# A change to a kernel

A Trainium2 kernel in Tile. Each change is traced through the code before it is run; then its result is given, and at the end why.

## The inputs

From the reference program:

~~~python
D_MODEL = 1024
BATCH = 1
SEQ = 256
DEPTH = 2
N_A_LAYERS = DEPTH // 2
N_B_LAYERS = DEPTH - N_A_LAYERS
N_SUBLAYERS = 3
GLA_HEADS = 4
GLA_DK = D_MODEL // 2 // GLA_HEADS
GLA_DV = D_MODEL // GLA_HEADS
GLA_GATE_RANK = 16
GLA_TAU = 16.0
GLA_CHUNK = 64
MLA_HEADS = 8
QK_NOPE = 128
QK_ROPE = 64
V_HEAD = 128
KV_LORA = 256
Q_LORA = 384
ROPE_THETA = 10000.0
Q_BLOCK = 128
D_FF = 2816
EPS = 1e-6
MAX_POS_OFFSET = 1024
kernel_name = 'gla_mla_yoco_hybrid'
_drawn_inputs = setup_inputs
def setup_inputs(seed: int = 0) -> dict:
    key = jax.random.key(seed)
    ks = jax.random.split(key, 24)
    D = D_MODEL
    f32 = jnp.float32
    def w(k, shape, fan_in):
        return jax.random.normal(k, shape, f32) * fan_in ** -0.5
    def gain(k, shape):
        return 1.0 + 0.1 * jax.random.normal(k, shape, f32)
    def bias(k, shape):
        return 0.01 * jax.random.normal(k, shape, f32)
    gla_in_cols = 2 * GLA_HEADS * GLA_DK + 2 * GLA_HEADS * GLA_DV + GLA_GATE_RANK
    offsets = jax.random.randint(ks[2], (BATCH, 1), 0, MAX_POS_OFFSET, dtype=jnp.int32)
    return {
        'x': jax.random.normal(ks[0], (BATCH, SEQ, D), f32),
        'c': jax.random.normal(ks[1], (BATCH, D), f32),
        'positions': offsets + jnp.arange(SEQ, dtype=jnp.int32)[None, :],
        'cond_w': w(ks[3], (DEPTH, D, 3 * N_SUBLAYERS * D), D),
        'cond_b': bias(ks[4], (DEPTH, 3 * N_SUBLAYERS * D)),
        'norm_g': gain(ks[5], (DEPTH, N_SUBLAYERS, 2, D)),
        'ffn_w_gu': w(ks[6], (DEPTH, 2, D, 2 * D_FF), D),
        'ffn_w_down': w(ks[7], (DEPTH, 2, D_FF, D), D_FF),
        'gla_w_in': w(ks[8], (N_A_LAYERS, D, gla_in_cols), D),
        'gla_w_gate_up': w(ks[9], (N_A_LAYERS, GLA_GATE_RANK, GLA_HEADS * GLA_DK), GLA_GATE_RANK),
        'gla_b_gate': 0.1 * jax.random.normal(ks[10], (N_A_LAYERS, GLA_HEADS * GLA_DK), f32),
        'gla_g_out': gain(ks[11], (N_A_LAYERS, GLA_DV)),
        'gla_w_out': w(ks[12], (N_A_LAYERS, GLA_HEADS * GLA_DV, D), GLA_HEADS * GLA_DV),
        'kv_g_in': gain(ks[13], (D,)),
        'kv_cond_w': w(ks[14], (D, 2 * D), D),
        'kv_cond_b': bias(ks[15], (2 * D,)),
        'mla_w_kv_a': w(ks[16], (D, KV_LORA + QK_ROPE), D),
        'mla_g_kv': gain(ks[17], (KV_LORA,)),
        'mla_w_kv_b': w(ks[18], (KV_LORA, MLA_HEADS * (QK_NOPE + V_HEAD)), KV_LORA),
        'mla_w_dq': w(ks[19], (N_B_LAYERS, D, Q_LORA), D),
        'mla_g_q': gain(ks[20], (N_B_LAYERS, Q_LORA)),
        'mla_w_uq': w(ks[21], (N_B_LAYERS, Q_LORA, MLA_HEADS * (QK_NOPE + QK_ROPE)), Q_LORA),
        'mla_w_out': w(ks[22], (N_B_LAYERS, MLA_HEADS * V_HEAD, D), MLA_HEADS * V_HEAD),
    }
def setup_inputs(seed=0):
    import zlib
    import numpy as np
    out = dict(_drawn_inputs(seed))
    spreads = {}
    factors = {'kv_cond_b': 8.0, 'mla_g_q': 4.422}
    for name, (base, spread) in spreads.items():
        noise = np.random.default_rng([zlib.crc32(name.encode()), seed]).standard_normal(out[name].shape)
        drawn = base * np.exp(spread * noise) if base else spread * noise
        out[name] = __import__('jax').numpy.asarray(drawn.astype(out[name].dtype))
    for name, factor in factors.items():
        out[name] = (out[name] * factor).astype(out[name].dtype)
    return out
~~~

## The kernel

This version passes the check below. Parts that the changes do not touch are left out, as marked.

~~~python
from contextlib import ExitStack
import heapq
import numpy as np
import concourse.bass as bass
import concourse.tile as tile
from concourse import mybir
from concourse._compat import with_exitstack
F32 = mybir.dt.float32
F32R = mybir.dt.float32r
BF16 = mybir.dt.bfloat16
U8 = mybir.dt.uint8
I32 = mybir.dt.int32
AF = mybir.ActivationFunctionType
ALU = mybir.AluOpType
AX = mybir.AxisListType
P = 128
D = 1024
KT = D // P
NFF = 11
EPS = 1e-6
NEG = -3.0e38
TAU = 16.0
FFN, GLA, MLA = 0, 1, 2
SUBS = [(0, 0, FFN), (0, 1, GLA), (0, 2, FFN), (1, 0, FFN), (1, 1, MLA), (1, 2, FFN)]
LAGS = [10.2799, 7.2443, 9.4799, 6.9606, 4.9599, -4.7389]
CAPS = [32, 28, 26, 31, 30, 31]
CHAIN = -2.2125
SPLIT = [-2.0349, 10.708, -3.7217, -4.1519, 3.4987, -4.2215]
LOAD = 4.1553
SPANS = [74.4236, 65.0, 142.1562, 97.1863, 50.9282, 86.2791]
COND = 18.33
KV_SHIFT = 12.14
AT_ONCE = -1000.0
OPENING = -940.0
PATIENCE = 0.405
NW, NRAW, NCRAW = 34, 4, 4
class Op:
    __slots__ = ("idx", "eng", "fn", "cost", "preds", "succ", "left", "ready", "key", "tiles", "first",
                 "start", "end", "cap", "urgent", "prev", "table", "banks")
class Order:
    LATENCY = {
        "dma": {"scalar": 2.0, "vector": 5.0, "tensor": 1.0},
        "tensor": {"tensor": 0.0, "scalar": 0.2, "vector": 0.2},
        "scalar": {"tensor": 0.27, "scalar": 0.15, "vector": 0.145},
        "vector": {"tensor": 0.256, "scalar": 0.17, "vector": 0.13, "gpsimd": 0.2},
        "gpsimd": {"vector": 0.06},
        "loads": {"vector": 3.0},
    }
    TABLE = {AF.Exp: 1, AF.Ln: 2, AF.Silu: 3, AF.Sin: 4}
    WRITES = ("out", "accum_out", "ap", "dst")
    def __init__(self, tc):
        self.tc, self.nc = tc, tc.nc
        self.ops = []
        self.h = 0
        self.pos = [0.0, 0.0]
        self.off = None
        self.at = None
        self.shift = 0.0
        self.sub = 0
        self.task = None
        self.cap = None
        self.along = self.queue = None
        self.last = {}
        self.hist = {}
        self.tags = {}
        self.tile_tag = {}
        self.tile_ops = {}
    def tile(self, pool, shape, dt, name, tag, bufs):
        t = pool.tile(list(shape), dt, name=name, tag=tag, bufs=bufs)
        self.tags[tag] = bufs
        self.tile_tag[t.tensor.name] = tag
        return t
    class Engine:
        def __init__(self, order, name):
            self.order, self.name = order, name
        def __getattr__(self, method):
            return lambda *args, **kw: self.order.note(self.name, method, args, kw)
    def engine(self, name):
        return Order.Engine(self, name)
    @staticmethod
    def region(ap):
        dims = list(ap.ap)
        step = dims[0][0]
        lo = ap.offset % step if step else ap.offset
        hi = lo + sum(s * (n - 1) for s, n in dims[1:] if s > 0) + 1
        p0 = ap.offset // step if step else 0
        if str(ap.space).endswith(bass.MemoryType.PSUM):
            lo, hi = lo // 512 * 512, -(-hi // 512) * 512
        return p0, p0 + dims[0][1], lo, hi
    def cost(self, eng, method, outs, ins, kw):
        o = outs[0]
        n = 1
        for d in o.shape[1:]:
            n *= d
        psum = any(str(i.space).endswith(bass.MemoryType.PSUM) for i in ins)
        if method == "dma_start":
            src = kw["in_"]
            return max(0.1, n * o.shape[0] * 4 / 360e3)
        if eng == "tensor":
            if method == "transpose":
                return 0.109
            if ins[0].dtype == F32R:
                return n / 2400.0 + 0.003 if n >= 256 else 0.213
            return max(n, 64) * 4 / 2400.0 + 0.005
        if eng == "scalar":
            ptr = sum(1 for k in ("scale", "bias") if isinstance(kw.get(k), bass.AP))
            return 0.833e-3 * n + (0.05 if psum else 0.092) + 0.093 * ptr + (0.09 if "accum_out" in kw else 0.0)
        if eng == "gpsimd":
            return (0.464 + 0.165 * (n - 1)) if kw.get("op") == ALU.pow else 0.05 + 1e-3 * n
        ptr = 0.06 if any(isinstance(kw.get(k), bass.AP) for k in ("scalar", "scalar1", "scalar2")) \
            and (method == "tensor_scalar" or not psum) and method != "tensor_tensor_reduce" else 0.0
        if method in ("tensor_copy", "tensor_scalar", "memset") and not psum \
                and not str(o.space).endswith(bass.MemoryType.PSUM) and n > 1:
            return 0.521e-3 * n + 0.068 + ptr
        if method == "tensor_reduce":
            n = 1
            for d in ins[0].shape[1:]:
                n *= d
        if psum and method in ("tensor_reduce", "tensor_tensor", "copy_predicated"):
            return 1.042e-3 * n + 0.068
        return 1.042e-3 * n + ptr + (0.125 if psum else 0.068) + (0.07 if method == "tensor_tensor_reduce" else 0.0)
    def note(self, eng, method, args, kw):
        nc = self.nc
        names = {"matmul": ("out", "lhsT", "rhs"), "memset": ("ap", "constant")}.get(method, ("out", "in_"))
        kw = dict(zip(names, args), **kw)
        outs = [v for k, v in kw.items() if k in self.WRITES and isinstance(v, bass.AP)]
        ins = [v for k, v in kw.items() if k not in self.WRITES and isinstance(v, bass.AP)]
        op = Op()
        op.idx = len(self.ops)
        op.eng = {"sync": "dma", "gpsimd": "loads"}[eng] if method == "dma_start" else eng
        op.fn = lambda: getattr(getattr(nc, eng), method)(**kw)
        op.table = self.TABLE.get(kw.get("func")) if eng == "scalar" else None
        op.cost = self.cost(eng, method, outs, ins, kw)
        h = self.h
        if self.at is not None:
            op.key = self.at
        else:
            op.key = self.pos[h] + LAGS[self.sub] * h + self.shift
            if eng == "tensor":
                self.pos[h] += op.cost
        if self.off is not None:
            op.key += self.off
        elif op.eng in ("dma", "loads"):
            op.key += LOAD
        elif eng != "tensor":
            op.key += CHAIN
        op.urgent = self.off is None or self.off == AT_ONCE
        op.cap = self.cap
        op.preds, op.tiles, op.first, op.prev, op.banks = {}, [], [], None, set()
        seen = set()
        for aps, write in ((ins, False), (outs, True)):
            for ap in aps:
                if str(ap.space).endswith(bass.MemoryType.DRAM):
                    continue
                name = ap.tensor.name
                r = self.region(ap)
                if eng != "tensor" and str(ap.space).endswith(bass.MemoryType.PSUM):
                    op.banks.update((name, b) for b in range(r[2], r[3], 512))
                hist = self.hist.setdefault(name, [])
                keep = []
                for e in hist:
                    (q, qr, qw) = e
                    if qr[0] < r[1] and r[0] < qr[1] and qr[2] < r[3] and r[2] < qr[3] and q is not op:
                        if write or qw:
                            op.preds[q.idx] = q
                        if write and r[0] <= qr[0] and qr[1] <= r[1] and r[2] <= qr[2] and qr[3] <= r[3]:
                            continue
                    keep.append(e)
                keep.append((op, r, write))
                self.hist[name] = keep
                if name in self.tile_tag and name not in seen:
                    seen.add(name)
                    if name not in self.tile_ops:
                        self.tile_ops[name] = 0
                        op.first.append(name)
                    self.tile_ops[name] += 1
                    op.tiles.append(name)
        if self.along is not None:
            self.tile_ops[self.along] = 0
            op.first.append(self.along)
        if method == "memset" and outs[0].tensor.name in self.tile_tag and self.ops:
            q = self.ops[-1]
            op.preds[q.idx] = q
        if self.queue is not None:
            q = self.last.get(self.queue)
            if q is not None:
                op.preds.setdefault(q.idx, q)
                op.prev = q
            self.last[self.queue] = op
        op.succ = []
        for q in op.preds.values():
            q.succ.append(op)
        op.left = len(op.preds)
        op.ready = 0.0
        self.ops.append(op)
    @staticmethod
    def latency(a, b):
        if b.eng in ("dma", "loads"):
            return 1.25
        if a.eng == "dma" and a.key < OPENING:
            return 1.0
        return Order.LATENCY[a.eng].get(b.eng, 0.2)
    def issue(self):
        engines = ("tensor", "scalar", "vector", "gpsimd", "dma", "loads")
        free = dict.fromkeys(engines, 0.0)
        pending = {e: [] for e in engines}
        avail = {e: [] for e in engines}
        slots = {t: [0.0] * n for t, n in self.tags.items()}
        wait = {t: [] for t in self.tags}
        left = dict(self.tile_ops)
        last = dict.fromkeys(left, 0.0)
        for op in self.ops:
            if op.left == 0:
                heapq.heappush(pending[op.eng], (0.0, op.key, op.idx, op))
        order = []
        table = None
        bank = {}
        while True:
            best = None
            for e in engines:
# ... lines 221 to 224 left out
                else:
                    continue
                if best is None or t < best[0]:
                    best = (t, e)
            if best is None:
                break
            t, e = best
            while pending[e] and pending[e][0][0] <= t + 1e-9:
                _, k, i, op = heapq.heappop(pending[e])
                heapq.heappush(avail[e], (k, i, op))
            if not avail[e]:
                continue
            free[e] = t
# ... lines 238 to 240 left out
            for n in op.first:
                tag = self.tile_tag[n]
                need[tag] = need.get(tag, 0) + 1
            for tag, c in need.items():
                s = slots[tag]
                c += max(0, self.tags[tag] - op.cap) if op.cap is not None and tag == "w" else 0
                if len(s) < c:
                    blocked = (tag, None)
# ... lines 249 to 252 left out
            if blocked:
                if blocked[1] is None:
                    wait[blocked[0]].append(op)
                else:
                    heapq.heappush(pending[e], (blocked[1], k, i, op))
                continue
            after = 0.0
            for b in op.banks:
                q = bank.get(b)
                if q is not None and q.eng != e:
                    after = max(after, q.end + self.latency(q, op))
            if after > t + 1e-9:
                heapq.heappush(pending[e], (after, k, i, op))
                continue
            if op.cost > 0.5 and not op.urgent:
                soon = [p for p in pending[e] if p[3].urgent and p[0] <= t + PATIENCE]
                if soon:
                    heapq.heappush(avail[e], (k, i, op))
# ... lines 271 to 273 left out
            for n in op.first:
                slots[self.tile_tag[n]].pop(0)
            if op.table is not None and op.table != table:
                table, t = op.table, t + 1.28
            op.start, op.end = t, t + op.cost
            free[e] = op.end
            for b in op.banks:
                bank[b] = op
            order.append(op)
            for n in op.tiles:
                left[n] -= 1
                tag = self.tile_tag[n]
                first = 1.25 if tag in ("raw", "craw") else 0.27
                last[n] = max(last[n], op.end + (2.0 if e == "dma" else first))
                if left[n] == 0:
                    tag = self.tile_tag[n]
                    slots[tag].append(last[n])
                    slots[tag].sort()
                    for w in wait[tag]:
                        heapq.heappush(pending[w.eng], (max(w.ready, last[n]), w.key, w.idx, w))
                    wait[tag] = []
            for q in op.succ:
                q.left -= 1
                q.ready = max(q.ready, op.end + (0.0 if q.prev is op else self.latency(op, q)))
                if q.left == 0:
                    heapq.heappush(pending[q.eng], (q.ready, q.key, q.idx, q))
        if len(order) != len(self.ops):
            stuck = {t: len(w) for t, w in wait.items() if w}
            raise RuntimeError(f"no order: {len(order)} of {len(self.ops)} issued, waiting {stuck} at {t:.1f}")
        order.sort(key=lambda o: (o.start, o.idx))
        place = {o.idx: i for i, o in enumerate(order)}
        assert all(place[i] < place[o.idx] for o in order for i in o.preds)
        self.end = max(o.end for o in order)
        prev = {}
        for op in order:
            ins = op.fn().ins
            for tag in {self.tile_tag[n] for n in op.first}:
                if tag in prev and prev[tag].engine != ins.engine:
                    self.tc.add_manual_dep(
# ... lines 313 to 316 left out
class Pair:
    def __init__(self, banks):
        self.banks = banks
    def __getitem__(self, at):
        rows, cols = at
        n = cols.start // 512
        return self.banks[n][rows, cols.start - 512 * n:cols.stop - 512 * n]
def _cody_waite():
    two_pi = 2.0 * np.pi
    parts, rest = [], two_pi
    for _ in range(3):
        m, e = np.frexp(rest)
        part = np.ldexp(np.floor(m * 256.0) / 256.0, e)
        parts.append(float(np.float32(part)))
        rest -= part
    parts.append(float(np.float32(rest)))
    return parts
@with_exitstack
def trunk_kernel(ctx: ExitStack, tc: tile.TileContext, a: dict, out: bass.AP):
    order = Order(tc)
    class nc:
        vector, scalar, tensor = order.engine("vector"), order.engine("scalar"), order.engine("tensor")
        gpsimd, sync = order.engine("gpsimd"), order.engine("sync")
    PSUM = bass.MemoryType.PSUM
    const = ctx.enter_context(tc.tile_pool(name="const", bufs=1))
    pool = ctx.enter_context(tc.tile_pool(name="pool", bufs=1))
    small = ctx.enter_context(tc.tile_pool(name="small", bufs=8))
    psum = ctx.enter_context(tc.tile_pool(name="psum", bufs=2, space=PSUM))
    def wtile(name, dt=F32, shape=(P, 1024)):
        return order.tile(pool, shape, dt, name, "w", NW)
    def raw_tile(tag="raw", bufs=NRAW):
        return order.tile(pool, [P, 1024], F32, tag, tag, bufs)
    def yt():
        return Pair([order.tile(psum, [P, 512], F32, "y", f"y{order.h}", 2) for _ in range(2)])
    def ut():
        return order.tile(psum, [P, 512], F32, "u", f"u{order.h}", 1)
    def tt():
        return order.tile(psum, [P, 512], F32, "t", f"t{order.h}", 1)
    def st(n=8, name="st"):
        return order.tile(small, [P, n], F32, name, f"s{n}", 12)
    warm = const.tile([P, 8], F32, name="warm")
    nc.vector.memset(warm, 0.0)
    nc.scalar.activation(out=warm, in_=warm, func=AF.Silu)
    order.at = -2000.0
    x_sb = [const.tile([P, D], F32, name=f"x{h}") for h in range(2)]
    cact = const.tile([P, D], F32, name="cact")
    crow = const.tile([8, P], F32, name="crow")
    nc.sync.dma_start(out=crow, in_=a["c"].rearrange("o (k p) -> (o k) p", k=8))
    nc.sync.dma_start(out=x_sb[0], in_=a["x"][0])
    NCOL = a["cols"].shape[1]
    cols = const.tile([P, NCOL], F32, name="cols")
    for o, n in ((0, 24), (144, 16)):
        nc.gpsimd.dma_start(out=cols[:, o:o + n], in_=a["cols"][:, o:o + n])
    order.at = -900.0
    for o, n in ((24, 120), (160, NCOL - 160)):
        nc.sync.dma_start(out=cols[:, o:o + n], in_=a["cols"][:, o:o + n])
    order.at = None
    for o in [72 * l + 24 * b + 8 for l in range(2) for b in range(3)] + [248]:
        nc.vector.tensor_scalar(out=cols[:, o:o + 8], in0=cols[:, o:o + 8], scalar1=1.0, scalar2=None, op0=ALU.add)
    C_CB, C_NG, C_KB, C_KG, C_GO, C_GQ, C_GKV = 0, 144, 240, 256, 264, 266, 269
    ident = const.tile([P, P], F32, name="ident")
    nc.gpsimd.memset(ident, 1.0)
    nc.gpsimd.affine_select(out=ident, in_=ident, pattern=[[-1, P]], compare_op=ALU.is_equal,
                            fill=0.0, base=0, channel_multiplier=1)
    junks = [const.tile([P, D], BF16, name=f"junk{i}") for i in range(2)]
    mhalf = const.tile([P, 8], F32, name="mhalf")
    nc.gpsimd.memset(mhalf, -0.5)
    epsilon = const.tile([P, 1], F32, name="epsilon")
    nc.vector.memset(epsilon, EPS)
    def busy(t, n):
        for i in range(n):
            nc.tensor.matmul(t[:, i % 4 * P:(i % 4 + 1) * P], ident, ident, start=True, stop=True)
    t = tt()
    busy(t, 6)
    nc.tensor.transpose(out=t[:, 0:8], in_=crow, identity=ident[0:8, 0:8])
    ccol = const.tile([P, 8], F32, name="ccol")
    nc.scalar.activation(out=ccol, in_=t[:, 0:8], func=AF.Silu)
    for b in range(2):
        t = tt() if b == 0 else ut()
        for i in range(4):
            c = 4 * b + i
            nc.tensor.transpose(out=t[:, i * P:(i + 1) * P], in_=ccol[:, c:c + 1].broadcast_to([P, P]), identity=ident)
        nc.scalar.copy(out=cact[:, b * 512:(b + 1) * 512], in_=t)
    busy(yt().banks[0], 5)
    L = {}
    def late_constants():
        tril = L["tril"] = const.tile([P, P], F32, name="tril")
        after = L["after"] = const.tile([P, P], F32, name="after")
        ind = L["ind"] = const.tile([P, 2], F32, name="ind")
        nc.gpsimd.memset(tril, 1.0)
        nc.gpsimd.affine_select(out=tril, in_=tril, pattern=[[1, P]], compare_op=ALU.is_ge,
                                fill=0.0, base=0, channel_multiplier=-1)
        nc.gpsimd.memset(tril[0:64, 64:128], 0.0)
        nc.gpsimd.memset(after, 1.0)
        nc.gpsimd.affine_select(out=after, in_=after, pattern=[[-1, P]], compare_op=ALU.is_gt,
                                fill=0.0, base=0, channel_multiplier=1)
        nc.gpsimd.memset(after[64:128, 0:64], 0.0)
        nc.gpsimd.memset(ind, 0.0)
        nc.gpsimd.memset(ind[0:64, 0:1], 1.0)
        nc.gpsimd.memset(ind[64:128, 1:2], 1.0)
        for name, m in (("tril_r", tril), ("after_r", after)):
            L[name] = const.tile([P, P], F32R, name=name)
            nc.vector.tensor_copy(out=L[name], in_=m)
        keep = L["keep"] = const.tile([P, 4, P], U8, name="keep")
        for h in range(4):
            nc.vector.tensor_copy(out=keep[:, h, :], in_=tril)
        causal = L["causal"] = const.tile([P, P], F32, name="causal")
        nc.gpsimd.memset(causal, 0.0)
        nc.gpsimd.affine_select(out=causal, in_=causal, pattern=[[-1, P]], compare_op=ALU.is_ge,
                                fill=NEG, base=0, channel_multiplier=1)
        wgate = L["wgate"] = const.tile([P, 512], F32, name="wgate")
        nc.gpsimd.memset(wgate, 0.0)
        nc.sync.dma_start(out=wgate[0:17, :], in_=a["gate_w"])
    cos_sb, sin_sb = [], []
    def rope_tables():
        invf = const.tile([P, 32], F32, name="invf")
        nc.sync.dma_start(out=invf, in_=a["inv_freq"].to_broadcast([P, 32]))
        c1, c2, c3, c4 = _cody_waite()
        magic = 12582912.0
        big = 4096.0
        for h in range(2):
            pi = st(1, "posi").bitcast(I32)
            nc.sync.dma_start(out=pi, in_=a["pos"][h])
            pf = st(1, "posf")
            nc.vector.tensor_copy(out=pf, in_=pi)
            r = const.tile([P, 32], F32, name=f"rot{h}")
            nc.vector.tensor_scalar(out=r, in0=invf, scalar1=pf, scalar2=None, op0=ALU.mult)
            k = const.tile([P, 32], F32, name=f"rotk{h}")
            for mul in (big, 1.0):
                nc.vector.tensor_scalar(out=k, in0=r, scalar1=float(1.0 / (2.0 * np.pi * mul)),
                                        scalar2=magic, op0=ALU.mult, op1=ALU.add)
                nc.vector.tensor_scalar(out=k, in0=k, scalar1=magic, scalar2=None, op0=ALU.subtract)
                for cc in (c1, c2, c3, c4):
                    nc.vector.scalar_tensor_tensor(out=r, in0=k, scalar=-cc * mul, in1=r,
                                                   op0=ALU.mult, op1=ALU.add)
            pi_f = float(np.nextafter(np.float32(np.pi), np.float32(0)))
            nc.vector.tensor_scalar(out=r, in0=r, scalar1=pi_f, scalar2=-pi_f, op0=ALU.min, op1=ALU.max)
            sn = const.tile([P, 32], F32, name=f"sin{h}")
            cs = const.tile([P, 32], F32, name=f"cos{h}")
            nc.scalar.activation(out=sn, in_=r, func=AF.Sin)
            nc.scalar.activation(out=k, in_=r, func=AF.Abs)
            nc.vector.tensor_scalar(out=k, in0=k, scalar1=-1.0, scalar2=float(np.pi / 2),
                                    op0=ALU.mult, op1=ALU.add)
            nc.scalar.activation(out=cs, in_=k, func=AF.Sin)
            cos_sb.append(cs)
            sin_sb.append(sn)
    cache = {}
    def split(src, width, name):
        hi = wtile(f"{name}h", F32R, (P, width))
        lo = wtile(f"{name}l", F32R, (P, width))
        order.off, order.cap = SPLIT[order.sub], CAPS[order.sub]
        order.along, order.queue = lo.tensor.name, "split"
        nc.scalar.copy(out=hi, in_=src)
        order.along = order.queue = None
        nc.vector.tensor_tensor(out=lo, in0=src, in1=hi, op=ALU.subtract)
        order.off = order.cap = None
        return hi, lo
    def weights(key, src, widths):
        if key not in cache:
            got = []
            for t, w in enumerate(widths):
                raw = raw_tile()
                order.queue = "load"
                nc.sync.dma_start(out=raw[:, :w], in_=src[t])
                order.queue = None
                got.append(split(raw[:, :w], w, "w"))
            cache[key] = got
        return cache.pop(key) if order.h else cache[key]
    def mm3(dst, xh, xl, wh, wl, first, last):
        nc.tensor.matmul(dst, xh, wh, start=first, stop=False)
        nc.tensor.matmul(dst, xh, wl, start=False, stop=False)
        nc.tensor.matmul(dst, xl, wh, start=False, stop=last)
    mods = {}
    ready = {}
    def cond_pair(key, src, dests, first=None):
        if key not in mods:
            mods[key] = const.tile([P, 16 if key == "kv" else 24], F32, name=f"mods_{key}")
        for t, (dc, bc) in enumerate(dests):
            v = raw_tile("craw", NCRAW)
            was = order.at
            if first is not None:
                order.at = first + t
            nc.sync.dma_start(out=v, in_=src[t])
            order.at = was
            nc.vector.tensor_tensor_reduce(out=v, in0=v, in1=cact, scale=1.0, scalar=cols[:, bc:bc + 1],
                                           op0=ALU.mult, op1=ALU.add, accum_out=mods[key][:, dc:dc + 1])
    def times_gain(key, j, n, g):
        m = mods[key][:, 8 + j:8 + j + n]
        nc.vector.tensor_tensor(out=m, in0=m, in1=cols[:, g + j:g + j + n], op=ALU.mult)
    def cond_ss(s):
        layer, sub, _ = SUBS[s]
        o = C_CB + layer * 72 + sub * 24
        g = C_NG + (layer * 3 + sub) * 16
        for j in range(8):
            yield lambda j=j: cond_pair(s, a["cond"][layer, sub * 12 + j], [(j, o + j), (8 + j, o + 8 + j)])
        def fin():
            times_gain(s, 0, 8, g)
            ready[("ss", s)] = (mods[s][:, 8:16], mods[s][:, 0:8])
        yield fin
    def cond_kv():
        for j in range(8):
            yield lambda j=j: cond_pair("kv", a["kv_cond"][j], [(j, C_KB + j), (8 + j, C_KB + 8 + j)])
        def fin():
            times_gain("kv", 0, 8, C_KG)
            ready["kv"] = (mods["kv"][:, 8:16], mods["kv"][:, 0:8])
        yield fin
# ... lines 523 to 545 left out
    def conditioning(tasks, span):
        start = order.pos[0]
        for i, task in enumerate(tasks):
            order.at, order.off = start + span * i / len(tasks), COND
            order.task = (start, i / len(tasks))
            task()
        order.task = None
        order.at = order.off = None
    def rstd(dst, ss, n=1):
        v = st(n, "var")
        nc.vector.tensor_scalar(out=v, in0=ss, scalar1=EPS, scalar2=None, op0=ALU.add)
        nc.gpsimd.tensor_tensor(out=dst, in0=v, in1=mhalf[:, :n], op=ALU.pow)
    def x_rstd(x):
        s2 = st(2, "ss2")
        for n in range(2):
            c = slice(n * 512, (n + 1) * 512)
            nc.scalar.activation(out=junks[order.h][:, c], in_=x[:, c], func=AF.Square, scale=1.0 / 32.0,
                                 accum_out=s2[:, n:n + 1])
        v = st(1, "var")
        nc.vector.tensor_scalar(out=v, in0=s2[:, 0:1], scalar1=s2[:, 1:2], scalar2=EPS, op0=ALU.add, op1=ALU.add)
        r = st(1, "rs")
        nc.gpsimd.tensor_tensor(out=r, in0=v, in1=mhalf[:, :1], op=ALU.pow)
        return r
    def post(h, y, gp, dst=None):
# ... lines 570 to 575 left out
        for n in range(2):
            c = slice(n * 512, (n + 1) * 512)
            nc.vector.scalar_tensor_tensor(out=x[:, c], in0=z[:, c], scalar=r, in1=x[:, c],
                                           op0=ALU.mult, op1=ALU.add)
            if dst is not None:
                nc.sync.dma_start(out=dst[:, c], in_=x[:, c])
    HL = 2
    XS = 2
    HI = [0, 1]
    def to_hilo(src32, hi, lo, act=False):
        if act:
            nc.scalar.copy(out=hi, in_=src32)
        else:
            nc.vector.tensor_copy(out=hi, in_=src32)
        nc.vector.tensor_tensor(out=lo, in0=src32, in1=hi, op=ALU.subtract)
    def pre(h, mod, keep=False):
# ... lines 592 to 601 left out
        for b in range(2):
            t = tt() if b == 0 else ut()
            for i in range(4):
                c = 4 * b + i
                nc.tensor.transpose(out=t[:, i * P:(i + 1) * P], in_=xs[:, c * P:(c + 1) * P], identity=ident)
            for i in range(4):
                c = 4 * b + i
                if b == 0:
                    nc.scalar.activation(out=h32[:, c, :], in_=t[:, i * P:(i + 1) * P], func=AF.Identity,
                                         scale=sc[:, c:c + 1], bias=sh[:, c:c + 1])
                else:
# ... lines 613 to 622 left out
    def transposed(src, n, hi, lo, gain=None):
        for b in range((n + 3) // 4):
            cs = range(4 * b, min(4 * b + 4, n))
            t = tt()
            for i, c in enumerate(cs):
                nc.tensor.transpose(out=t[:, i * P:(i + 1) * P], in_=src[:, c * P:(c + 1) * P], identity=ident)
            if gain is None:
                w = len(cs) * P
                nc.scalar.copy(out=hi[:, 4 * b:4 * b + len(cs), :], in_=t[:, :w])
                nc.vector.tensor_tensor(out=lo[:, 4 * b:4 * b + len(cs), :], in0=t[:, :w],
                                        in1=hi[:, 4 * b:4 * b + len(cs), :], op=ALU.subtract)
            else:
                for i, c in enumerate(cs):
                    nc.scalar.activation(out=hi[:, c, :], in_=t[:, i * P:(i + 1) * P], func=AF.Copy,
                                         scale=gain(c))
                    nc.vector.scalar_tensor_tensor(out=lo[:, c, :], in0=t[:, i * P:(i + 1) * P],
                                                   scalar=gain(c), in1=hi[:, c, :],
                                                   op0=ALU.mult, op1=ALU.subtract)
    def project_out(key, name, src_hi, src_lo, y):
        for j in range(4):
            ws = weights((key, j), a[name][j], [1024, 1024])
            for t in range(2):
                k = 2 * j + t
                for n in range(2):
                    c = slice(n * 512, (n + 1) * 512)
                    mm3(y[:, c], src_hi[:, k, :], src_lo[:, k, :], ws[t][0][:, c], ws[t][1][:, c],
                        k == 0, k == KT - 1)
    NS = 4
    first = {}
    class Sides:
        def __init__(self, tiles, h):
            self.tiles, self.h = tiles, h
        def __getitem__(self, at):
            k = at[1]
            return self.tiles[k // 4][:, k % 4, self.h, :]
    def start():
        o = C_CB
        both = (P, 4, 2, P)
        xT = [wtile("xT", F32, both) for _ in range(2)]
        def normed(h):
            order.h = h
            xs = wtile("xs")
            v, r = st(1, "var"), st(1, "rs")
            order.at = (-600.0, -580.0)[h]
            nc.vector.tensor_tensor_reduce(out=xs, in0=x_sb[h], in1=x_sb[h], scale=1.0 / D, scalar=epsilon,
                                           op0=ALU.mult, op1=ALU.add, accum_out=v)
            nc.gpsimd.tensor_tensor(out=r, in0=v, in1=mhalf[:, :1], op=ALU.pow)
            for b in range(2):
                c = slice(b * 512, (b + 1) * 512)
                if h == 0:
                    nc.scalar.activation(out=xs[:, c], in_=x_sb[h][:, c], func=AF.Copy, scale=r)
                else:
                    nc.vector.tensor_scalar(out=xs[:, c], in0=x_sb[h][:, c], scalar1=r, scalar2=None, op0=ALU.mult)
            order.at = None
            for b in range(2):
                t = tt() if b == 0 else ut()
                for i in range(4):
                    c = 4 * b + i
                    nc.tensor.transpose(out=t[:, i * P:(i + 1) * P], in_=xs[:, c * P:(c + 1) * P], identity=ident)
                order.at = (-595.0, -575.0)[h]
                nc.scalar.copy(out=xT[b][:, :, h, :], in_=t.rearrange("p (i k) -> p i k", i=4))
                order.at = None
            order.h = 0
        hi = [wtile("hhi", F32R, both) for _ in range(2)]
        lo = [wtile("hlo", F32R, both) for _ in range(2)]
        h32 = [wtile("h32", F32, both) for _ in range(2)]
        hh = [(Sides(hi, h), Sides(lo, h)) for h in range(2)]
        us = []
        m = None
        for k in range(KT):
            if k == 0:
                normed(0)
                order.at = -590.0
            cond_pair(0, a["cond"][0, k], [(k, o + k), (8 + k, o + 8 + k)], -1000.0 + 10 * k)
            times_gain(0, k, 1, C_NG)
            order.at = None
            w = []
            for p in range(2):
                raw = raw_tile()
                order.queue = "load"
                order.at = -1000.0 + 10 * k + 4 + p
                nc.sync.dma_start(out=raw, in_=a["w_start"][k, p])
                order.queue = None
                order.at = (-574.0, -560.0)[p] if k == 0 else None
                w.append(split(raw, 1024, "w"))
                order.at = None
            if k == 0:
                order.at = -995.5
                nc.sync.dma_start(out=x_sb[1], in_=a["x"][1])
                order.at = None
                normed(1)
                for h in range(2):
                    order.h = h
                    y = yt()
                    us.append([ut(), tt(), y.banks[0], y.banks[1]])
                order.h = 0
                order.pos[1] = order.pos[0]
                m = mods[0]
            b, e = k // 4, k % 4
            for h in range(2):
# ... lines 723 to 725 left out
                for dst in (hi, h32):
                    nc.scalar.activation(out=dst[b][:, e, h], in_=xT[b][:, e, h], func=AF.Identity,
                                         scale=m[:, 8 + k:9 + k], bias=m[:, k:k + 1])
                nc.vector.tensor_tensor(out=lo[b][:, e, h], in0=h32[b][:, e, h], in1=hi[b][:, e, h],
# ... lines 730 to 744 left out
    def gated(u, sg=None):
        if sg is None:
            sg = order.tile(pool, [P, 256], F32, "sg", "sg", 3)
        nc.scalar.activation(out=sg, in_=u[:, 0:256], func=AF.Silu)
        nc.vector.tensor_tensor(out=sg, in0=u[:, 256:512], in1=sg, op=ALU.mult)
        return sg
    def ffn(h, s, hh):
        layer, sub, _ = SUBS[s]
        f = 0 if sub == 0 else 1
        hi, lo = hh
        y = yt()
        def down(j, sg):
            ghi = order.tile(pool, [P, 2, P], F32R, "ghi", "ghi", 2)
            glo = order.tile(pool, [P, 2, P], F32R, "glo", "glo", 2)
            transposed(sg, 2, ghi, glo)
            ws = weights(("dn", s, j), a["w_dn"][(layer * 2 + f) * NFF + j], [1024, 1024])
            for n in range(2):
                for t in range(2):
                    c = slice(n * 512, (n + 1) * 512)
                    mm3(y[:, c], ghi[:, t, :], glo[:, t, :], ws[t][0][:, c], ws[t][1][:, c],
                        j == 0 and t == 0, j == NFF - 1 and t == 1)
        due = []
        for j in range(NFF):
            if (h, j) in first:
                due.append((j, first.pop((h, j))))
            else:
                u = ut()
                for q in range(2):
                    ws = weights(("gu", s, j, q), a["w_gu"][((layer * 2 + f) * NFF + j) * 2 + q], [1024, 1024])
                    for t in range(2):
                        wh = ws[t][0].rearrange("p (k n) -> p k n", k=2)
                        wl = ws[t][1].rearrange("p (k n) -> p k n", k=2)
                        for e in range(2):
                            k = q * 4 + t * 2 + e
                            mm3(u, hi[:, k, :], lo[:, k, :], wh[:, e, :], wl[:, e, :], k == 0, k == KT - 1)
                due.append((j, gated(u)))
            while len(due) > 1 or due and j == NFF - 1:
                down(*due.pop(0))
        return y
    states = {}
    def gla(h, s, hh):
        hi, lo = hh
        def column(idx, widths_k, n):
            u = ut()
            k = 0
            for pi, piece in enumerate(a["gla_in"][idx]):
                ws = weights(("gin", idx, pi), piece, [kk * n for kk in widths_k[pi]])
                for (wh, wl), kk in zip(ws, widths_k[pi]):
                    wh = wh.rearrange("p (k n) -> p k n", k=kk)
                    wl = wl.rearrange("p (k n) -> p k n", k=kk)
                    for e in range(kk):
                        mm3(u[:, :n], hi[:, k, :], lo[:, k, :], wh[:, e, :], wl[:, e, :], k == 0, k == KT - 1)
                        k += 1
            return u
# ... lines 799 to 801 left out
        gl = order.tile(small, [P, P], F32, "gl", "gl", 2)
# ... lines 803 to 810 left out
        glT = order.tile(small, [P, P], F32, "glT", "glT", 2)
        nc.vector.tensor_copy(out=glT, in_=t[:, 0:P])
        z = tt()
        nc.tensor.matmul(z, glT, L["wgate"], start=True, stop=True)
# ... lines 815 to 829 left out
        def summed(dst, mask):
            nc.tensor.matmul(dst, mask, lah, start=True, stop=False)
            nc.tensor.matmul(dst, mask, lal, start=False, stop=True)
# ... lines 833 to 843 left out
            nc.tensor.matmul(dec_ps[:, 2 * hd:2 * hd + 2], la[:, hd * P:(hd + 1) * P], L["ind"], start=True, stop=True)
# ... lines 845 to 929 left out
    def rope(dst, src, cs, sn, nh):
        cb = cs.rearrange("p (o d) -> p o d", o=1).broadcast_to([P, nh, 32])
        sb = sn.rearrange("p (o d) -> p o d", o=1).broadcast_to([P, nh, 32])
        t = wtile("rt", F32, (P, 2, nh, 32))
        x1, x2 = src[:, :, 0:32], src[:, :, 32:64]
        nc.vector.tensor_tensor(out=dst[:, :, 0:32], in0=x1, in1=cb, op=ALU.mult)
        nc.vector.tensor_tensor(out=t[:, 0], in0=x2, in1=sb, op=ALU.mult)
        nc.vector.tensor_tensor(out=dst[:, :, 32:64], in0=x1, in1=sb, op=ALU.mult)
        nc.vector.tensor_tensor(out=t[:, 1], in0=x2, in1=cb, op=ALU.mult)
        nc.vector.tensor_tensor(out=dst[:, :, 0:32], in0=dst[:, :, 0:32], in1=t[:, 0], op=ALU.subtract)
        nc.vector.tensor_tensor(out=dst[:, :, 32:64], in0=dst[:, :, 32:64], in1=t[:, 1], op=ALU.add)
    def mla_kv(h, xn):
# ... lines 942 to 953 left out
        kvs["krT", h] = const.tile([P, 2, P], F32, name=f"krT{h}")
# ... lines 955 to 1001 left out
    def mla(h, s, hh):
# ... lines 1003 to 1019 left out
        r = st(1, "rsq")
        nc.gpsimd.tensor_tensor(out=r, in0=v1, in1=mhalf[:, :1], op=ALU.pow)
        nc.vector.tensor_scalar(out=cq, in0=cq, scalar1=r, scalar2=None, op0=ALU.mult)
        qhi = wtile("qhi", F32R, (P, 3, P))
        qlo = wtile("qlo", F32R, (P, 3, P))
        transposed(cq, 3, qhi, qlo, gain=lambda c: cols[:, C_GQ + c:C_GQ + c + 1])
        qn_ps = yt()
        for k in range(3):
            ws = weights(("uqn", k), [a["uq_n"][k]], [1024])
# ... lines 1029 to 1047 left out
        for b in range(2):
            t = tt()
            for i in range(4):
                nc.tensor.transpose(out=t[:, i * P:(i + 1) * P], in_=qn[:, (4 * b + i) * P:(4 * b + i + 1) * P],
                                    identity=ident)
            nc.scalar.copy(out=qT[:, 4 * b:4 * b + 4, :], in_=t)
        t = tt()
        for i in range(4):
            nc.tensor.transpose(out=t[:, i * P:(i + 1) * P], in_=qr[:, 1, i * P:(i + 1) * P], identity=ident)
        nc.scalar.copy(out=qrT, in_=t)
        ohi, olo = wtile("ahi", F32R, (P, 8, P)), wtile("alo", F32R, (P, 8, P))
        nb = h + 1
        for g in range(2):
            pr = wtile("pr", F32, (P, 4, nk))
            for gg in range(nb):
# ... lines 1063 to 1079 left out
                for i in range(per):
                    nc.scalar.activation(out=pr[:, gg * per + i, :], in_=sv[:, i, :], func=AF.Exp, scale=scale,
                                         bias=mx[:, i:i + 1], accum_out=sm[:, i:i + 1])
                nc.vector.reciprocal(out=sm[:, :per], in_=sm[:, :per])
# ... lines 1084 to 1087 left out
            for kb in range(nb):
                t = tt()
                for i in range(4):
                    nc.tensor.transpose(out=t[:, i * P:(i + 1) * P], in_=pr[:, i, kb * P:(kb + 1) * P], identity=ident)
                nc.scalar.copy(out=pT[:, kb], in_=t)
            o = tt()
            for i in range(4):
                hd = 4 * g + i
                for kb in range(nb):
                    nc.tensor.matmul(o[:, i * P:(i + 1) * P], kvs["v", kb][:, hd * P:(hd + 1) * P], pT[:, kb, i, :],
                                     start=(kb == 0), stop=(kb == nb - 1))
            nc.scalar.copy(out=ohi[:, 4 * g:4 * g + 4, :], in_=o)
            nc.vector.tensor_tensor(out=olo[:, 4 * g:4 * g + 4, :], in0=o, in1=ohi[:, 4 * g:4 * g + 4, :],
                                    op=ALU.subtract)
        y = yt()
        project_out("mout", "mla_out", ohi, olo, y)
        return y
    def half(h):
        order.h = h
        for s, (layer, sub, kind) in enumerate(SUBS):
            order.sub = s
            if h == 0:
                tasks = list(cond_gate(s))
                if s + 1 < len(SUBS):
                    tasks += cond_ss(s + 1)
                if s == 3:
                    tasks += cond_kv()
                conditioning(tasks, SPANS[s])
                if s == 0:
                    late_constants()
                if s == 2:
                    rope_tables()
            if s == 0:
                hh = begin[h]
            else:
                hh, xn = pre(h, ready[("ss", s)], s == 3)
                if s == 3:
                    kv_x = xn
            if kind == MLA:
                order.shift = KV_SHIFT
                mla_kv(h, kv_x)
                order.shift = 0.0
            y = {FFN: ffn, GLA: gla, MLA: mla}[kind](h, s, hh)
            post(h, y, ready[("gp", s)], out[h] if s == len(SUBS) - 1 else None)
    begin = start()
    half(0)
    half(1)
    order.issue()
def _pieces(w, kts, col0, n):
    k = w.shape[0] // P
    v = w[:, col0:col0 + n].reshape(k, P, n).transpose(1, 0, 2)
    res, o = [], 0
    for kk in kts:
        res.append(np.ascontiguousarray(v[:, o:o + kk]).reshape(P, kk * n))
        o += kk
    return res
def _halves(v):
    return np.ascontiguousarray(np.swapaxes(v.reshape(*v.shape[:-1], 2, 1024), -2, -3))
def _layout(i):
    L = {}
# ... lines 1148 to 1159 left out
    def col(v):
        return np.asarray(v).reshape(-1, P).T
    L["cols"] = np.ascontiguousarray(np.concatenate(
        [col(i["cond_b"]), col(i["norm_g"]), col(i["kv_cond_b"]), col(i["kv_g_in"]), col(i["gla_g_out"]),
         col(i["mla_g_q"]), col(i["mla_g_kv"])], axis=1))
# ... lines 1165 to 1191 left out
def kernel(**inputs):
    import concourse.bacc as bacc
    from concourse.bass_utils import run_bass_kernel_spmd
    L = _layout({k: np.asarray(v) for k, v in inputs.items()})
    nc = bacc.Bacc("TRN2", target_bir_lowering=False, num_devices=1)
    arrays, a = {}, {}
    for name, v in L.items():
        arrays[f"in_{name}"] = v
        a[name] = nc.dram_tensor(f"in_{name}", v.shape, mybir.dt.from_np(v.dtype), kind="ExternalInput").ap()
    out = nc.dram_tensor("out", (2, P, D), F32, kind="ExternalOutput").ap()
# ... lines 1202 to 1211 left out
~~~

## The check

Each version is built for the chip and then run in the instruction-level simulator with its race detector on. The run must end, and the outputs must be finite and agree with the reference within bounds. A version can fail by a data race, a semaphore race, a deadlock, NaN or inf, wrong values, a read of memory that it has not written, or a refusal by the build. The simulator fills memory that was never written with NaN and refuses most reads of bytes that still belong to an earlier tile. Tile gives a tile its slot at its first write; tiles of one tag take their slots in the order in which the code first writes them, while other ready work may be reordered; a deadlock over slots is found when the kernel is built. The race detector takes semaphore waits and drains, with what follows from them, as order. Queue order serves between TensorE's matmuls and transposes, except in the row-tile case below; on another engine it does not order a compute instruction's write after an earlier compute instruction's read, whatever the distance. It also counts as data races, when nothing orders them, two engines on one PSUM bank and 32-partition quadrant, reads included; two matmuls from different row tiles of one tiling mode into one bank and quadrant; and two Pool instructions in which different Q7 cores both read or both write the same 16 partitions, the cores being counted from each operand's start partition. A wait on an engine's compute instruction covers its earlier compute instructions. Most reads of SBUF or PSUM bytes last written under another tensor's name are refused, padding included.

## Change 1, to the kernel above

~~~diff
--- before.py
+++ after.py
@@ -31,6 +31,7 @@
 COND = 18.33
 KV_SHIFT = 12.14
 AT_ONCE = -1000.0
+BUSY = [2, 1, 5, 9]
 OPENING = -940.0
 PATIENCE = 0.405
 NW, NRAW, NCRAW = 34, 4, 4
@@ -59,7 +60,7 @@
         self.sub = 0
         self.task = None
         self.cap = None
-        self.along = self.queue = None
+        self.along = self.queue = self.after = None
         self.last = {}
         self.hist = {}
         self.tags = {}
@@ -181,6 +182,8 @@
         if method == "memset" and outs[0].tensor.name in self.tile_tag and self.ops:
             q = self.ops[-1]
             op.preds[q.idx] = q
+        if self.after is not None:
+            op.preds.setdefault(self.after.idx, self.after)
         if self.queue is not None:
             q = self.last.get(self.queue)
             if q is not None:
@@ -357,7 +360,12 @@
     warm = const.tile([P, 8], F32, name="warm")
     nc.vector.memset(warm, 0.0)
     nc.scalar.activation(out=warm, in_=warm, func=AF.Silu)
+    ident = const.tile([P, P], F32, name="ident")
     order.at = -2000.0
+    nc.gpsimd.memset(ident, 1.0)
+    nc.gpsimd.affine_select(out=ident, in_=ident, pattern=[[-1, P]], compare_op=ALU.is_equal,
+                            fill=0.0, base=0, channel_multiplier=1)
+    made = order.ops[-1]
     x_sb = [const.tile([P, D], F32, name=f"x{h}") for h in range(2)]
     cact = const.tile([P, D], F32, name="cact")
     crow = const.tile([8, P], F32, name="crow")
@@ -365,8 +373,10 @@
     nc.sync.dma_start(out=x_sb[0], in_=a["x"][0])
     NCOL = a["cols"].shape[1]
     cols = const.tile([P, NCOL], F32, name="cols")
+    order.after = made
     for o, n in ((0, 24), (144, 16)):
         nc.gpsimd.dma_start(out=cols[:, o:o + n], in_=a["cols"][:, o:o + n])
+    order.after = None
     order.at = -900.0
     for o, n in ((24, 120), (160, NCOL - 160)):
         nc.sync.dma_start(out=cols[:, o:o + n], in_=a["cols"][:, o:o + n])
@@ -374,10 +384,6 @@
     for o in [72 * l + 24 * b + 8 for l in range(2) for b in range(3)] + [248]:
         nc.vector.tensor_scalar(out=cols[:, o:o + 8], in0=cols[:, o:o + 8], scalar1=1.0, scalar2=None, op0=ALU.add)
     C_CB, C_NG, C_KB, C_KG, C_GO, C_GQ, C_GKV = 0, 144, 240, 256, 264, 266, 269
-    ident = const.tile([P, P], F32, name="ident")
-    nc.gpsimd.memset(ident, 1.0)
-    nc.gpsimd.affine_select(out=ident, in_=ident, pattern=[[-1, P]], compare_op=ALU.is_equal,
-                            fill=0.0, base=0, channel_multiplier=1)
     junks = [const.tile([P, D], BF16, name=f"junk{i}") for i in range(2)]
     mhalf = const.tile([P, 8], F32, name="mhalf")
     nc.gpsimd.memset(mhalf, -0.5)
@@ -387,17 +393,18 @@
         for i in range(n):
             nc.tensor.matmul(t[:, i % 4 * P:(i % 4 + 1) * P], ident, ident, start=True, stop=True)
     t = tt()
-    busy(t, 6)
+    busy(t, BUSY[0])
     nc.tensor.transpose(out=t[:, 0:8], in_=crow, identity=ident[0:8, 0:8])
     ccol = const.tile([P, 8], F32, name="ccol")
     nc.scalar.activation(out=ccol, in_=t[:, 0:8], func=AF.Silu)
+    busy(yt().banks[0], BUSY[1])
     for b in range(2):
         t = tt() if b == 0 else ut()
         for i in range(4):
             c = 4 * b + i
             nc.tensor.transpose(out=t[:, i * P:(i + 1) * P], in_=ccol[:, c:c + 1].broadcast_to([P, P]), identity=ident)
         nc.scalar.copy(out=cact[:, b * 512:(b + 1) * 512], in_=t)
-    busy(yt().banks[0], 5)
+    busy(yt().banks[0], BUSY[2])
     L = {}
     def late_constants():
         tril = L["tril"] = const.tile([P, P], F32, name="tril")
@@ -655,6 +662,7 @@
         def __getitem__(self, at):
             k = at[1]
             return self.tiles[k // 4][:, k % 4, self.h, :]
+    powers = []
     def start():
         o = C_CB
         both = (P, 4, 2, P)
@@ -667,6 +675,7 @@
             nc.vector.tensor_tensor_reduce(out=xs, in0=x_sb[h], in1=x_sb[h], scale=1.0 / D, scalar=epsilon,
                                            op0=ALU.mult, op1=ALU.add, accum_out=v)
             nc.gpsimd.tensor_tensor(out=r, in0=v, in1=mhalf[:, :1], op=ALU.pow)
+            powers.append(order.ops[-1])
             for b in range(2):
                 c = slice(b * 512, (b + 1) * 512)
                 if h == 0:
@@ -692,6 +701,7 @@
         for k in range(KT):
             if k == 0:
                 normed(0)
+                busy(yt().banks[0], BUSY[3])
                 order.at = -590.0
             cond_pair(0, a["cond"][0, k], [(k, o + k), (8 + k, o + 8 + k)], -1000.0 + 10 * k)
             times_gain(0, k, 1, C_NG)
@@ -1114,7 +1124,9 @@
                     tasks += cond_kv()
                 conditioning(tasks, SPANS[s])
                 if s == 0:
-                    late_constants()
+                    order.after = powers[1]
+                late_constants()
+                order.after = None
                 if s == 2:
                     rope_tables()
             if s == 0:
~~~

### Trace

1. The hunks, in order.
- `BUSY = [2, 1, 5, 9]`: counts of warm-up matmuls.
- `self.after` joins the `Order` state.
- `note` adds `self.after` to `op.preds` when it is set.
- `ident` with its `memset` and `affine_select` moves up under `order.at = -2000.0`; `made` is the `affine_select` op.
- The two GpSimd DMAs into `cols[:, 0:24]` and `cols[:, 144:160]` get `made` as predecessor.
- The old `ident` block is removed.
- `busy(t, 2)` on tag `t0`; a new `busy(yt().banks[0], 1)` on tag `y0`; the old `busy` on `y0` keeps 5.
- `powers` collects the `pow` op of each `normed(h)`.
- A new `busy(yt().banks[0], 9)` after `normed(0)`, tag `y0`.
- In `half`, `order.after = powers[1]` stands under `if s == 0:`; `late_constants()` and `order.after = None` stand one level out.

2. `order.after`. Does the extra predecessor form a cycle or break `issue`? `op.preds.setdefault(self.after.idx, self.after)` comes before `op.succ`, `q.succ.append(op)` and `op.left = len(op.preds)`, so the count includes it. The predecessor is always an op already noted, with a lower index. `latency` returns 1.25 when `b.eng in ("dma", "loads")`; for gpsimd to gpsimd `.get(b.eng, 0.2)` gives 0.2, gpsimd to vector 0.06. The edge only moves the place in the emitted order; data waits remain those of Tile.

3. `ident`. Written by the `memset`, then read and rewritten by `affine_select`, over all 128 partitions from partition 0, so each Q7 core stays on its own 16 partitions. The first reader is `nc.tensor.matmul(..., ident, ident, ...)` in `busy`, which `note` records as depending on the `affine_select` through `hist`, and that on the `memset`. The neighbours on GpSimd are now the `cols` DMAs, which touch `cols` only, then the `mhalf` memset. No shared bytes. The removed block carried only the same two instructions.

4. `busy(t, 2)`. i = 0, 1 write `t[:, 0:128]` and `t[:, 128:256]`, each `start=True, stop=True`. Then the transpose writes `t[:, 0:8]` and the `Silu` reads `t[:, 0:8]` only. The transpose uses 8 rows, a different tile size from the 128-row matmuls; Tile tracks the write-after-write on tile `t`, and the columns 256:512 no longer written are read by nothing. The next `tt()` tile is filled on all four 128-column blocks before `nc.scalar.copy(..., in_=t)`.

5. Tag `y0`, 2 slots. `yt()` makes two tiles; `banks[1]` is never written in a `busy` call, so it takes no slot, neither in `op.first` nor in Tile. First writes in code order: A (1 matmul, columns 0:128), B (5 matmuls, i % 4 = 0, 1, 2, 3, 0), C (9 matmuls, i % 4 = 0..3, 0..3, 0), then `y.banks[0]`, `y.banks[1]` of `us`. A takes slot 0, B slot 1, C needs A released. A, B and C depend on `ident` alone and have no readers, so each is released after its last matmul. Can a `us` tile hold both slots while C waits? The `us` tiles are first written by matmuls on lines 730 to 744, left out; those need `hi`, which derives from transposes keyed by `pos[0]`, while C is ready once `ident` exists. In the model of `issue` C runs early or waits for a freed slot. All writes are 128-row matmuls on TensorE, ordered by the queue; no other engine touches A, B or C. PSUM tags remain y0, y1 (2 banks each), u0, u1, t0, t1: 8 banks.

6. `powers`. `normed(0)` and `normed(1)` both run in `start()` at k == 0, and `begin = start()` precedes `half(0)`, so `powers[1]` exists.

7. Indentation of `late_constants()`. In the diff it has 16 spaces, level with `if s == 0:` and `if s == 2:`, inside `if h == 0:`. It therefore runs at s = 0, 1, 2, 3, 4, 5 of half 0: six calls instead of one. Each call creates `tril`, `after`, `ind`, `tril_r`, `after_r`, `keep`, `causal`, `wgate` again with `const.tile(..., name=...)` and replaces the entries of `L`.

8. What do repeated names in `const` mean? The pool is `tc.tile_pool(name="const", bufs=1)` and no tag is passed, so the tag comes from the name and tiles of one name share one slot. That tile names may repeat is shown by `order.tile(psum, ..., "y", ...)`, and that `tensor.name` is distinct per tile is shown by `self.tile_tag[t.tensor.name] = tag` with per-tile counts. So six `wgate` tiles W0..W5 share one slot; no space is added. Were the tags distinct, five more sets of 512·5 + 8 + 512 + 2048 bytes, about 25 KiB per partition, would be needed; the code gives no ground for that reading.

9. Who reads which copy? Half 0, s = 1 (GLA): `nc.tensor.matmul(z, glT, L["wgate"], ...)` reads W1. Half 0, s = 4 (MLA) takes the copy of `causal` made at s = 4, on lines left out. `half(1)` is traced after `half(0)` ends, so its GLA at s = 1 reads W5, and likewise the last `ind`, `tril_r`, `after_r`, `keep`. Contents are equal in every copy, so values are not at issue.

10. Does the `Order` model see the sharing? These tiles bypass `order.tile`, so they are absent from `tile_tag`; `op.first` is empty and no slot is modelled. The `nc.gpsimd.memset(wgate, 0.0)` of calls 1 to 5 has no predecessor (`order.after` is None, the tensor is fresh), so `op.left == 0` and it is pending at time 0.0. GpSimd is mostly idle, so these are issued at the start, in key order W1, W2, ..., W5. Call 0 waits on `powers[1]`, so W0 is first written after W1.

11. Slot allocation in Tile, one slot. W1 takes it at its memset near time 0. W2's first write needs W1 released, which needs the GLA matmul of half 0 at s = 1. W2..W5 wait, and so does W0, in tag order. W5 is held until the GLA of half 1 reads it. That alone could resolve if everything else were free to move, so the question is whether the reader of W5 must precede the release of an earlier copy.

12. `causal`: C4 is read by the MLA of half 0 at s = 4, C5 by the MLA of half 1. `late_constants` builds it for no other visible use; the reading lines 1063 to 1079 are left out. C5 waits for half 0's MLA scores, which the lag allows. For `wgate`: W5 is available only after half 0's gate matmul and the DMAs of W2..W4 and W5. Cross-constraints come from the other tags: `weights` caches split tiles of tag `w` until half 1 pops them, with `NW` = 34 slots first written in emitted order. Half 1's GLA stalls on `keep`, `ind`, `tril_r`, `after_r` copy 5 until half 0's last read of copy 1, while the model emitted half 1 about 7 µs (`LAGS[1]`) behind half 0. Half 0's later GLA ops first write `w` tiles that were emitted after half 1's earlier ones; half 1's `summed` with `tril_r` copy 5 holds `w` tiles and waits on half 0's release. With first writes fixed in emitted order across `w`, `t`, `u`, `y`, a wait of half 0 on a `w` tile that half 1 writes only after its stalled matmul closes a cycle. `keep` is read late in half 0, and its copy 5 is needed equally late in half 1; `tril` itself (source of `tril_r`, `keep`) chains all six copies through the vector copies: `tril` copy 2 is held until `keep` copy 2 is written, that is until half 0's last `keep` read, and `tril_r` copy 5 needs `tril` copy 5. So half 1's early `summed` waits on half 0's late `keep` read, against the emitted interleave.

13. Weighing. Steps 2 to 6 close. Steps 7 to 12 show six copies of each constant contending for one slot, unseen by `Order`, with half 1's GLA tied to releases in half 0 and shared-tag order running the other way. Tile guards slot reuse, so a race or stale read is not expected; the exact GLA lines are left out, so the cycle is probable rather than counted. The forecast is a slot deadlock found at build, with a refusal for space or names second.

Verdict before the run: it deadlocks (chance of passing: 14 in 100).

### Result

The version deadlocked.

~~~text
DeadlockException: Deadlock detected!
Tile ind_644 (needed by I-2170, InstMemset from kernel.py::132) is waiting for a slot of tag 'ind' (without tag= or offset=, a tile's tag is its name) of pool 'const' (bufs=1); all of that tag's slots are held by ind_452.
Tile tril_r_645 (needed by I-2186, InstTensorCopy from kernel.py::132) is waiting for a slot of tag 'tril_r' (without tag= or offset=, a tile's tag is its name) of pool 'const' (bufs=1); all of that tag's slots are held by tril_r_453.
Tile wgate_649 (needed by I-2184, InstMemset from kernel.py::132) is waiting for a slot of tag 'wgate' (without tag= or offset=, a tile's tag is its name) of pool 'const' (bufs=1); all of that tag's slots are held by wgate_457.
Tile tril_976 (needed by I-2202, InstMemset from kernel.py::132) is waiting for a slot of tag 'tril' (without tag= or offset=, a tile's tag is its name) of pool 'const' (bufs=1); all of that tag's slots are held by tril_642.
Tile after_977 (needed by I-2206, InstMemset from kernel.py::132) is waiting for a slot of tag 'after' (without tag= or offset=, a tile's tag is its name) of pool 'const' (bufs=1); all of that tag's slots are held by after_643.
Tile causal_1451 (needed by I-2278, InstMemset from kernel.py::132) is waiting for a slot of tag 'causal' (without tag= or offset=, a tile's tag is its name) of pool 'const' (bufs=1); all of that tag's slots are held by causal_1287.
Tile craw_133 (needed by I-2327, InstDMACopy from kernel.py::132) is waiting for a slot of tag 'craw' (without tag= or offset=, a tile's tag is its name) of pool 'pool' (bufs=4); all of that tag's slots are held by craw_104, craw_105, craw_125, craw_126.
If the tiles on a line above must be live at the same time, raise bufs= for their tag or give some of them another tag.
  line 1218, in kernel: with tile.TileContext(nc) as tc:
~~~

## Trying a fix

Step 7 found it: `late_constants()` runs six times. The message shows later copies stuck in one-slot `const` tags: `ind_644` behind `ind_452`, `wgate_649` behind `wgate_457`, `causal_1451` behind `causal_1287`. The `craw_133` line is likely a consequence. The repair is one call, at s = 0.

~~~diff
--- before.py
+++ after.py
@@ -1126,6 +1126,6 @@
                 if s == 0:
                     order.after = powers[1]
-                late_constants()
-                order.after = None
+                    late_constants()
+                    order.after = None
                 if s == 2:
                     rope_tables()
~~~

One call under `if s == 0:` makes each constant once, so no tile of `const` waits for a slot that another copy holds, and both halves read the same entries of `L`. The edge to `powers[1]` stays and points to an earlier op. What remains is risk from the new emitted order: the `busy` tiles on the two slots of `y0`, and `craw` with its 4 slots if its wait had another source. Both look unlikely to block. Chance of passing: 90 in 100.

The patched version passed the check.

The run confirms that one call of `late_constants()` cures the fault in the check; the patched version was not run on a chip. The `craw` wait went too, which bears out the likely link but not its exact path. The patch gives up only the repeated calls: `BUSY`, `made` and the edge to `powers[1]` stay. They passed together, and no run tested any of those hunks alone.

## Why change 1 failed

The deciding rule comes from the message: a tile made without `tag=` or `offset=` has its name as its tag, and `const` has `bufs=1`, so a repeated name waits for the earlier copy's last use. `Order` models slots only for tiles from `order.tile`, so it gave no protection. Such a wait is only a delay as long as that last use can still run; the message lists the waits that never ended, but not the path by which they close into a cycle, and the GLA lines are left out. Before the change, the call stood under `if s == 0:` inside `if h == 0:`, which made each constant once.

On a chip. The build stops while the instructions are being ordered, so no program exists and nothing reaches a chip.

The trace in hindsight. Steps 7, 8 and 10 reached the cause: the six calls, the slot shared by name, and the absence of these slots from `Order`. The message confirms step 8's tag rule and removes the doubt about a space refusal.

Step 8's sum is right: 512 bytes each for `tril`, `after`, `tril_r`, `after_r`, `causal` and `keep`, 8 for `ind` and 2048 for `wgate` make 5128 bytes a set, and five sets make 25640 bytes, about 25 KiB.

For the write-after-write on `t` in step 4, between the `busy` matmuls and the transpose there is only TensorE queue order, without a wait. This had no part in the failure, and the patched version passes with those lines unchanged.

Step 12 rested on left-out GLA lines and guessed a cycle through `w` and half 1. The message lists no `w` wait, but one on `craw`, which points to an earlier stall in the conditioning.

To carry over. When a diff changes lines around a call that allocates tiles, check the call's indentation and count how often it now runs. Tiles of one tag, which for an untagged tile without an offset is its name, share the `bufs` slots of that tag, so a tile beyond that count waits for an earlier one's last use; the build deadlocks where that use cannot come before the waiting write.
